# A change to a kernel

A Trainium2 kernel in raw Bass. Each change is traced through the code before it is run; then its result is given, and at the end why.

## The inputs

From the reference program:

~~~python
D_MODEL = 1024
BATCH = 1
SEQ = 512
DEPTH = 2
N_EVEN = (DEPTH + 1) // 2
N_ODD = DEPTH // 2
NORM_EPS = 1e-6
SSD_HEAD_DIM = 64
SSD_HEADS = 16
SSD_GROUPS = 2
SSD_HEADS_PER_GROUP = SSD_HEADS // SSD_GROUPS
SSD_STATE = 128
SSD_CHUNK = 128
CONV_WIDTH = 4
D_SSM = SSD_HEADS * SSD_HEAD_DIM
CONV_DIM = D_SSM + 2 * SSD_GROUPS * SSD_STATE
GLA_HEADS = 4
GLA_KEY_DIM = D_MODEL // 2
GLA_VAL_DIM = D_MODEL
GLA_HEAD_K = GLA_KEY_DIM // GLA_HEADS
GLA_HEAD_V = GLA_VAL_DIM // GLA_HEADS
GLA_GATE_RANK = 16
GLA_GATE_NORM = 16.0
GLA_CHUNK = 64
IN_SIZES = (D_SSM, CONV_DIM, SSD_HEADS, GLA_KEY_DIM, GLA_KEY_DIM, GLA_VAL_DIM, GLA_VAL_DIM, GLA_GATE_RANK)
IN_COLS = sum(IN_SIZES)
MIX_WIDTH = D_SSM + GLA_VAL_DIM
MLA_HEADS = 16
MLA_NOPE = 64
MLA_ROPE = 32
MLA_V = 64
MLA_Q_RANK = 384
MLA_KV_RANK = 256
ROPE_THETA = 10000.0
ATTN_BLOCK = 128
FFN_HIDDEN = -(-(8 * D_MODEL) // (3 * 256)) * 256
DEPTH_2 = 1
HG_HEADS = 8
HG_DK = 128
HG_DV = 128
HG_CHUNK = 64
RET_HEADS = 4
def setup_inputs(seed=0):
    out = dict(first_inputs(seed))
    for name, value in second_inputs(seed + 1).items():
        if name != "x":
            out[name + "_2"] = value
    return out
def setup_inputs(seed=0):
    import zlib
    import numpy as np
    out = dict(_drawn_inputs(seed))
    spreads = {}
    factors = {'ssd_norm': 2.933,
     'gla_norm': 3.985,
     'mix_norm_odd': 5.926,
     'q_lora_norm': 8.0,
     'kv_lora_norm': 6.973,
     'q_nope_norm': 8.0,
     'q_rope_norm': 8.0,
     'k_nope_norm': 8.0,
     'k_rope_norm': 8.0,
     'norm_mix_w_2': 3.226,
     'hg_norm_w_2': 24.043,
     'norm_ffn_w_2': 27.424,
     'final_norm_w_2': 7.752}
    for name, (base, spread) in spreads.items():
        noise = np.random.default_rng([zlib.crc32(name.encode()), seed]).standard_normal(out[name].shape)
        drawn = base * np.exp(spread * noise) if base else spread * noise
        out[name] = jnp.asarray(drawn.astype(out[name].dtype))
    for name, factor in factors.items():
        out[name] = (out[name] * factor).astype(out[name].dtype)
    return out
~~~

## The kernel

This version passes the check below. Parts that the changes do not touch are left out, as marked.

~~~python
import math
from contextlib import ExitStack, nullcontext
import numpy as np
import concourse.bass as bass
from concourse import mybir
F32 = mybir.dt.float32
F32R = mybir.dt.float32r
I32 = mybir.dt.int32
U32 = mybir.dt.uint32
BF16 = mybir.dt.bfloat16
ALU = mybir.AluOpType
ACT = mybir.ActivationFunctionType
AX = mybir.AxisListType
P = 128
T = 512
D = 1024
DT = D // P
NCH = T // P
# ... lines 19 to 25 left out
class Tally:
    def __init__(self, nc, ctx, name):
        self.sem = ctx.enter_context(nc.semaphore(name))
        self.base = 0
    def at(self, n):
        return self.base + n
    def close(self, n):
        self.base += n
class Chain:
    def __init__(self, tally, engine):
        self.tally, self.engine, self.n = tally, engine, 0
# ... lines 37 to 42 left out
def const_table():
# ... lines 44 to 60 left out
    out["iota"] = np.broadcast_to(s.astype(f), (P, P)).copy()
# ... lines 62 to 80 left out
    for h in range(16):
        sel[h, h * P:(h + 1) * P] = 1.0
    out["sel"] = sel
    return out
# ... lines 85 to 91 stand in the diff
    CONST_AT[_k] = (_at, _v.shape[1])
    _at += _v.shape[1]
CONST_W = _at
COL_AT, COL_W = {}, 0
# ... lines 96 to 102 left out
class Core:
    def __init__(self, nc, ctx, dram):
        self.nc, self.ctx, self.dram, self.n_tensors = nc, ctx, dram, 0
# ... lines 106 to 120 left out
        self.ps = ctx.enter_context(nc.psum_tensor("ps", [P, 8, T], F32))
        def tally(name):
            return Tally(nc, ctx, name)
# ... lines 124 to 137 left out
        self.summed = tally("summed")
# ... lines 139 to 163 left out
    def sb(self, ctx, name, shape, dt=F32):
        self.n_tensors += 1
        t = ctx.enter_context(self.nc.sbuf_tensor(f"{name}_{self.n_tensors}", shape, dt))
        self.place[t.name] = self.nc.sbuf_base - 4 * math.prod(shape[1:])
        return t
# ... lines 169 to 171 left out
    def tally(self, name):
        self.n_tallies += 1
        return self.spent.pop() if self.spent else Tally(self.nc, self.ctx, f"{name}_{self.n_tallies}")
    def spend(self, n, *tallies):
        for t in tallies:
            t.close(n)
        self.spent += tallies
# ... lines 179 to 181 left out
        at, n = CONST_AT[name]
# ... lines 183 to 186 left out
    at = CONST_AT["ident"][0]
# ... lines 188 to 191 left out
        at = slice(s * SLOT, s * SLOT + D)
# ... lines 193 to 251 left out
def root(c, act, width):
    rs = c.ps[:, RS, :]
    act.wait_ge(c.summed.sem, c.summed.at(1))
# ... lines 255 to 262 left out
class Input:
    def __init__(self, c, ctx, weight, sq=None, hi=None, lo=None):
# ... lines 265 to 296 left out
    def sum(self, pe):
        c = self.c
        pe.wait_ge(c.squares_added.sem, c.squares_added.at(DT - 1))
        pe.matmul(c.ps[:, RS, :], c.ones, c.r[:], start=True, stop=True).then_inc(c.summed.sem, 1)
    def root(self, act):
        c = self.c
        rs = c.ps[:, RS, :]
        act.wait_ge(c.summed.sem, c.summed.at(1))
# ... lines 305 to 349 left out
    at = slice(SLOT, SLOT + width)
# ... lines 351 to 354 left out
    at = slice(SLOT, SLOT + width)
# ... lines 356 to 359 left out
    def __init__(self, c, ctx, weight, width=D, whole=None, ends=None, halves=None):
# ... lines 361 to 450 left out
        at = slice(s * SLOT, s * SLOT + piece.shape[1])
# ... lines 452 to 459 left out
        at = slice(k * P, (k + 1) * P)
# ... lines 461 to 464 left out
        mm = pe.matmul(out, w_lo[:, k * P:(k + 1) * P], x_hi(k), start=False, stop=stop and k == n - 1)
# ... lines 466 to 476 left out
def linear_block(c, ctx, w, kt, nb, hi, lo, dst, add, src, then, beside, root_of, normal, more, extra=(), rest=0,
# ... lines 478 to 489 left out
    scaled, turned = scaled or takes, True
# ... lines 491 to 515 left out
    with opened(c, run) as block:
        @block.sync
        def _(sp):
            def one(i, r, q, m, s):
# ... lines 520 to 524 left out
                if extra and not head and m - loads < len(extra):
                    if m == loads:
                        sp.wait_ge(c.bank_free.sem, c.bank_free.at(2))
                    to, of, tally = extra[m - loads]
                    sp.dma_start(to, of).then_inc(tally.sem, 16)
            if head:
                for to, of, tally in extra:
                    sp.dma_start(to, of).then_inc(tally.sem, 16)
# ... lines 533 to 647 left out
        def _(pe):
# ... lines 649 to 702 left out
            if root_of:
# ... lines 704 to 706 left out
                pe.matmul(c.ps[:, RS, :], c.ones, sq[:, (nb - 1) % 4, :], start=False, stop=True).then_inc(c.summed.sem, 1)
# ... lines 708 to 967 left out
class FirstTiles:
# ... lines 969 to 973 left out
        self.made, self.cut = c.tally("first_normal"), c.tally("first_high")
# ... lines 975 to 982 left out
    def high(self, act, k):
        act.wait_ge(self.made.sem, self.made.at(k + 1))
        act.copy(self.hi(k), self.src(k)).then_inc(self.cut.sem, 1)
    def low(self, engine, k):
        engine.wait_ge(self.cut.sem, self.cut.at(k + 1))
# ... lines 988 to 995 left out
        at = slice(k * P, (k + 1) * P)
# ... lines 997 to 1007 left out
class Convolution:
# ... lines 1009 to 1014 left out
        self.summed, self.made, self.done = c.tally("conv_sum"), c.tally("conv_made"), c.tally("conv_silu")
# ... lines 1016 to 1025 left out
    def tile(self, dve, n):
# ... lines 1027 to 1030 left out
        else:
            dve.tensor_scalar(y, x[:, k, :], c.col("conv_w", 4 * k + 3), None, ALU.mult).then_inc(self.summed.sem, 1)
            self.sums += 1
        for back in range(1, 4):
            if back > 1 or n < self.EARLY:
                dve.wait_ge(self.summed.sem, self.summed.at(self.sums))
            ins = dve.scalar_tensor_tensor(y[:, back:T], x[:, k, 0:T - back], c.col("conv_w", 4 * k + 3 - back), y[:, back:T],
                                           ALU.mult, ALU.add)
            if back < 3:
                self.sums += 1
                ins.then_inc(self.summed.sem, 1)
# ... lines 1042 to 1065 left out
WID = 1280
class StateSpace:
    def __init__(self, c, ctx, small):
        self.c, self.small = c, small
        self.decay = c.sb(ctx, "decay", [P, NH, T])
# ... lines 1071 to 1075 left out
        tally = c.tally
# ... lines 1077 to 1086 left out
    def rows(self, ctx):
# ... lines 1088 to 1114 left out
    def keep_cb(self, dve, g):
        c = self.c
        dve.wait_ge(self.cb_made.sem, self.cb_made.at(g + 1))
        dve.tensor_tensor(self.cbm[:, g, :, :], c.ps[:, 4 + g, :].rearrange("p (j t) -> p j t", j=NCH),
                          c.tri.unsqueeze(1).broadcast_to([P, NCH, P]), ALU.mult).then_inc(self.cb_kept.sem, 1)
    def weights(self, dve, g, j):
        dve.wait_ge(self.cb_kept.sem, self.cb_kept.at(g + 1))
        dve.wait_ge(self.decay_made.sem, self.decay_made.at(2 * g + 2))
        to = self.decay[:, 8 * g:8 * g + 8, j * P:(j + 1) * P]
# ... lines 1124 to 1127 left out
    def sync(self, sp, m):
# ... lines 1129 to 1140 left out
        if m == 8:
            for odd in range(2):
                sp.dma_start(self.carried[64 * odd:64 * odd + 64, :, :],
                             d["acum"].rearrange("(k b) t -> k b t", b=2)[:, odd, P:T].unsqueeze(0)
                             .broadcast_to([64, DT, T - P])).then_inc(self.carried_loaded.sem, 16)
# ... lines 1146 to 1210 left out
def ssd(c, z, xbc, state, then, first, first_low, block):
# ... lines 1212 to 1215 left out
    with ExitStack() as ctx:
        tally = c.tally
        xdt = c.over(c.w_lo, "xdt", [P, NCH, D], F32)
        Bt = c.sb(ctx, "b_rows", [P, NG, CARRY, P])
        S = c.sb(ctx, "state", [P, NG, CARRY, T])
# ... lines 1221 to 1228 left out
        with nullcontext(block):
# ... lines 1230 to 1350 left out
            def _(pool):
                pool.sem_inc(c.lo_done.sem, 2)
                for n in range(2 * CARRY):
                    g, j = n // CARRY, n % CARRY
                    pool.wait_ge(x_kept.sem, x_kept.at(4 * g + j + 1))
                    pool.tensor_tensor(S[:, g, j, :].rearrange("p (h d) -> p h d", d=64),
                                       xdt[:, j, g * T:(g + 1) * T].rearrange("p (h d) -> p h d", d=64),
                                       state.to_end[:, j, 8 * g:8 * g + 8].unsqueeze(2).broadcast_to([P, 8, 64]),
# ... lines 1359 to 1370 left out
            def _(dve):
                def keep_x(n):
                    j, f = n % 4, n // 4
                    dve.wait_ge(x_turned.sem, x_turned.at(n + 1))
                    dve.tensor_tensor(xdt[:, j, f * T:(f + 1) * T].rearrange("p (h d) -> p h d", d=64),
                                      c.ps[:, 4 + n % 2, :].rearrange("p (h d) -> p h d", d=64),
                                      state.dtT[:, j, 8 * f:8 * f + 8].unsqueeze(2).broadcast_to([P, 8, 64]),
                                      ALU.mult).then_inc(x_kept.sem, 1)
                decayed = [0]
                def states(n):
                    g, j = n // CARRY, n % CARRY
                    dve.wait_ge(s_summed.sem, s_summed.at(n + 1))
                    if j:
                        dve.wait_ge(s_made.sem, s_made.at(n))
                        dve.tensor_tensor(S[:, g, j, :].rearrange("p (h d) -> p h d", d=64),
                                          S[:, g, j - 1, :].rearrange("p (h d) -> p h d", d=64),
                                          state.ends[:, j, 8 * g:8 * g + 8].unsqueeze(2).broadcast_to([P, 8, 64]), ALU.mult
# ... lines 1388 to 1475 left out
def forget_attention(c, q, k, F, v, out, roots, gate, masks, masks_loaded, fill, first, block):
    nc = c.nc
    H, LV, MASKED = 8, 7, 4
# ... lines 1479 to 1484 stand in the diff
        S = c.sb(ctx, "S", [P, 2, CARRY, P])
        sq = c.sb(ctx, "sq", [P, 2, T])
        tally = c.tally
# ... lines 1488 to 1493 stand in the diff
            tally("gated"))
        last_gated = tally("last_gated")
        def level(h, l):
            return 2 * MASKED * (h // 2) + 2 * l + h % 2 + 1
        def region(h, l):
            return 2 * (LV - MASKED) * (h // 2) + 2 * (l - MASKED) + h % 2 + 1
# ... lines 1500 to 1517 left out
        def cut(t, j):
            return t[:, j * P:(j + 1) * P]
        FILL = ((3, 3, 2, 3, 2, 3, 2, 3, 2, 3, 2, 3, 2, 3), (2, 2, 2, 1, 2, 2, 1, 2, 2, 1, 2, 2, 1, 2),
                (2, 2, 2, 1, 2, 2, 1, 2, 2, 1, 2, 2, 1, 2), (2, 1, 2, 1, 2, 1, 2, 1, 0, 0, 0, 0, 0, 0))
        TURN, STATE, OUT, SUM = [5] * (H - 1) + [3], [7] * (H - 1) + [4], [5] * (H - 1) + [6], [7] * (H - 1) + [2]
        with nullcontext(block):
            @block.sync
            def _(sp):
                fill.sync(sp)
            @block.tensor
# ... lines 1528 to 1551 stand in the diff
                        mm = pe.matmul(c.ps[rows, BASE[h % 2], right], k(h)[:, left], q(h)[:, right], start=True, stop=True)
                    mm.then_inc(region_done.sem, 1)
                def turn(h):
                    pe.wait_ge(moved.sem, moved.at(move(h, LV)))
                    if h == H - 1:
                        pe.wait_ge(c.bank_free.sem, c.bank_free.at(2 + fill.nb))
                    elif h:
                        pe.wait_ge(turn_kept.sem, turn_kept.at(h))
                        pe.wait_ge(o_free.sem, o_free.at(h // 2 * 2))
                    for j in range(CARRY):
                        mm = pe.transpose(cut(c.ps[:, TURN[h], :], j), cut(k(h), j), c.ident)
                    mm.then_inc(turned.sem, 1)
                def states(h):
                    pe.wait_ge(turn_kept.sem, turn_kept.at(h + 1))
# ... lines 1566 to 1569 left out
                    for j in range(CARRY):
                        mm = pe.matmul(cut(c.ps[:, STATE[h], :], j), cut(kendT[:, h % 2, :], j), cut(v(j), h), start=True, stop=True)
                    mm.then_inc(s_summed.sem, 1)
                def outputs(h):
                    pe.wait_ge(base_kept.sem, base_kept.at(h + 1))
# ... lines 1575 to 1577 left out
                    for j in range(NCH):
                        o = cut(c.ps[:, OUT[h], :], j)
                        mm = pe.matmul(o, cut(v(j), h), cut(A[:, h % 4, :], j), start=True, stop=j == 0)
                        if j:
                            mm = pe.matmul(o, S[:, h % 2, j - 1, :], cut(q(h), j), start=False, stop=True)
                    mm.then_inc(summed.sem, 1)
                def sum_squares(h):
                    if 0 < h < H - 1:
                        pe.wait_ge(sum_kept.sem, sum_kept.at(h))
                    pe.wait_ge(o_squared.sem, o_squared.at(h + 1))
                    pe.matmul(c.ps[:, SUM[h], :], c.ones, sq[:, h % 2, :], start=True, stop=True).then_inc(o_summed.sem, 1)
                pe.sem_inc(c.piece_free.sem, 2)
                diagonal(0)
                diagonal(1)
                for a in range(0, H, 2):
                    for l in range(LV):
# ... lines 1594 to 1597 left out
                        if a and l == 0:
                            turn(a - 2)
                            turn(a - 1)
                        if a and l in (1, 2):
# ... lines 1602 to 1613 stand in the diff
                states(H - 1)
                outputs(H - 2)
                outputs(H - 1)
                pe.wait_ge(kept.sem, kept.at(MASKED * H))
# ... lines 1618 to 1623 left out
            @block.scalar
            def _(act):
                def keep_turn(h):
                    act.wait_ge(turned.sem, turned.at(h + 1))
# ... lines 1628 to 1633 stand in the diff
                        act.wait_ge(o_summed.sem, o_summed.at(h - 1))
                    act.activation(sq[:, h % 2, :], c.ps[:, OUT[h], :], ACT.Square).then_inc(o_squared.sem, 1)
                    if h < H - 2:
                        act.copy(out(h), c.ps[:, OUT[h], :]).then_inc(o_free.sem, 1)
                def keep_sum(h):
                    act.wait_ge(o_summed.sem, o_summed.at(h + 1))
                    act.copy(k(h), c.ps[:, 7, :]).then_inc(sum_kept.sem, 1)
                def head_log(h, n):
                    act.wait_ge(sum_kept.sem, sum_kept.at(h + n))
                    act.activation(roots(h, n), roots(h, n), ACT.Ln, bias=c.eps[:], scale=1.0 / P).then_inc(o_log.sem, n)
                def head_root(h, n):
                    act.wait_ge(o_log.sem, o_log.at(h + n))
                    act.activation(roots(h, n), roots(h, n), ACT.Exp, scale=-0.5).then_inc(o_rstd.sem, n)
                def sum_log(h):
                    act.wait_ge(o_summed.sem, o_summed.at(h + 1))
                    act.activation(k(h), c.ps[:, SUM[h], :], ACT.Ln, bias=c.eps[:], scale=1.0 / P).then_inc(o_log.sem, 1)
                act.preload_act_table(ACT.Silu)
                fill.high(act, 2)
                fill.high(act, 3)
# ... lines 1653 to 1658 stand in the diff
                    if a == H - 4:
                        act.preload_act_table_set(LOG_AND_EXP)
                        head_log(0, H - 4)
                        head_root(0, H - 4)
# ... lines 1663 to 1667 left out
                        fill.high(act, fill.nb)
                        fill.high(act, fill.nb + 1)
                    outputs(a)
# ... lines 1671 to 1676 stand in the diff
                    else:
                        keep_sum(a)
                    keep_sum(a + 1)
# ... lines 1680 to 1700 left out
            def _(dve):
                dve.sem_inc(c.bank_free.sem, 2)
                def decay(h, l):
                    if l == 0:
                        dve.wait_ge(diag_done.sem, diag_done.at(h + 1))
                        dve.tensor_tensor(q(h), q(h), F(h, 1).rearrange("p h t -> p (h t)"), ALU.mult).then_inc(q_made.sem, 1)
                        return
                    w = 2 ** (l - 1)
                    if l == 1:
                        dve.wait_ge(q_made.sem, q_made.at(h + 1))
                    else:
                        dve.wait_ge(moved.sem, moved.at(move(h, l - 1)))
                        dve.wait_ge(grown.sem, grown.at(growth(h, l - 1)))
                    if l <= MASKED:
                        dve.wait_ge(level_done.sem, level_done.at(level(h, l - 1)))
                    else:
                        dve.wait_ge(region_done.sem, region_done.at(region(h, l - 1)))
                    both = key_and_query_halves(h, w)
                    dve.tensor_tensor(both, both, left_and_right_products(h, w), ALU.mult).then_inc(moved.sem, 1)
                def grow(a, l):
                    w = 2 ** (l - 1)
                    if l > 1:
# ... lines 1723 to 1744 stand in the diff
                    dve.wait_ge(s_summed.sem, s_summed.at(h + 1))
                    for j in range(CARRY):
                        n = CARRY * h + j
                        bank = cut(c.ps[:, STATE[h], :], j)
                        if j:
                            dve.wait_ge(s_made.sem, s_made.at(n))
                            dve.scalar_tensor_tensor(S[:, h % 2, j, :], S[:, h % 2, j - 1, :], dec[:, h, j:j + 1], bank,
                                                     ALU.mult, ALU.add).then_inc(s_made.sem, 1)
                        else:
                            dve.tensor_copy(S[:, h % 2, 0, :], bank).then_inc(s_made.sem, 1)
                def last_gate(h):
                    dve.wait_ge(fill.curved.sem, fill.curved.at(h + 1))
                    dve.wait_ge(o_squared.sem, o_squared.at(h + 1))
                    dve.tensor_tensor(out(h), c.ps[:, OUT[h], :], gate(h), ALU.mult).then_inc(last_gated.sem, 1)
                def normal(h):
                    if h < H - 2:
                        dve.wait_ge(gated.sem, gated.at(h + 1))
                    else:
                        dve.wait_ge(last_gated.sem, last_gated.at(h - H + 3))
# ... lines 1764 to 1772 stand in the diff
                                keep(h, l - 1)
                            decay(h, l)
                            if l == LV:
                                keep_base(h)
# ... lines 1777 to 1782 stand in the diff
                            fill.evict(dve, EVICT.index((a, l)))
                states(H - 2)
                states(H - 1)
# ... lines 1786 to 1802 left out
            @block.gpsimd
            def _(pool):
                def gated_head(h):
# ... lines 1806 to 1811 stand in the diff
                    fill.low(pool, m)
                gated_head(0)
                gated_head(1)
                fill.low(pool, 6)
                fill.low(pool, 7)
                gated_head(2)
                gated_head(3)
                gated_head(4)
# ... lines 1820 to 1827 stand in the diff
    c.spend((LV - MASKED) * H, region_done)
    c.spend(H * LV, moved)
    c.spend(H // 2 * LV, grown)
# ... lines 1831 to 1833 left out
class Decayed:
    def __init__(self, c, ctx, early, q, k, B):
# ... lines 1836 to 1838 left out
        self.A = c.sb(ctx, "scores", [P, 2, T])
        self.later = c.sb(ctx, "later", [P, P], I32)
# ... lines 1841 to 1843 left out
        tally = c.tally
        self.spread, self.grown, self.shrunk, self.gains_left, self.gains = (
            tally("spread"), tally("grown"), tally("shrunk"), tally("gains_left"), tally("gains"))
        self.decayed, self.carried, self.zeroed = tally("decayed"), tally("carried"), tally("zeroed")
# ... lines 1848 to 1853 left out
    def vector(self, dve):
        B4 = self.B[:].rearrange("p h (j w) -> p h j w", w=P)
        mid = self.middles()
        def spread(h):
# ... lines 1858 to 1860 left out
            dve.tensor_tensor(self.E[:, h % 2, 0, :].rearrange("p (n w) -> p n w", w=64), b,
                              b[:, :, 31:32].broadcast_to([P, 8, 64]), ALU.subtract).then_inc(self.spread.sem, 1)
        def decay(h):
            q, k = self.q(h), self.k(h)
            dve.wait_ge(self.grown.sem, self.grown.at(h + 1))
            dve.scalar_tensor_tensor(q, q, 128.0 ** -0.5, self.E[:, h % 2, 1, :], ALU.mult, ALU.mult).then_inc(self.decayed.sem, 1)
            dve.wait_ge(self.shrunk.sem, self.shrunk.at(h + 1))
            dve.tensor_tensor(k, k, self.E[:, h % 2, 0, :], ALU.mult).then_inc(self.decayed.sem, 1)
        spread(0)
        spread(1)
        dve.tensor_tensor(self.gain[:, 0, :, :].rearrange("p h (j x) -> p h j x", x=2),
                          B4[:, :, :, P - 1].unsqueeze(3).broadcast_to([P, 4, NCH, 2]),
                          mid.rearrange("p h (j x) -> p h j x", x=2), ALU.subtract).then_inc(self.gains_left.sem, 1)
        dve.tensor_tensor(self.gain[:, 1, :, 0:4], mid[:, :, 1:8:2], mid[:, :, 0:8:2], ALU.subtract).then_inc(self.gains_left.sem, 1)
        dve.memset(self.A[:], 0.0).then_inc(self.zeroed.sem, 1)
        dve.tensor_copy(self.later[:], self.c.tri).then_inc(self.zeroed.sem, 1)
        for h in range(4):
            decay(h)
            if h + 2 < 4:
                spread(h + 2)
    def carry(self, dve):
        for h in range(4):
            def by(to, of, gain):
                n = gain.shape[1]
                dve.tensor_tensor(to.rearrange("p (n w) -> p n w", w=64), of, gain.unsqueeze(2).broadcast_to([P, n, 64]),
# ... lines 1886 to 1911 left out
    def close(self):
        self.c.spend(4, self.spread, self.grown, self.shrunk, self.gains)
        self.c.spend(2, self.gains_left, self.zeroed)
        self.c.spend(8, self.decayed)
        self.c.spend(12, self.carried)
def direct_attention(c, x, v, out, gate, roots, fill, first, block):
    nc = c.nc
    H, W = 4, 2 * P
    with ExitStack() as ctx:
        kendT = c.sb(ctx, "kendT", [P, 2, T])
        S = c.sb(ctx, "S", [P, 2, 3, W])
        sq = c.sb(ctx, "sq", [P, 2, T])
        tally = c.tally
        scored, kept, turned, turn_kept = tally("scored"), tally("kept"), tally("turned"), tally("turn_kept")
        s_summed, s_made, summed, o_free = tally("s_summed"), tally("s_made"), tally("summed"), tally("o_free")
        o_squared, o_summed, sum_kept, o_log, o_rstd, gated = (
            tally("o_squared"), tally("o_summed"), tally("sum_kept"), tally("o_log"), tally("o_rstd"), tally("gated"))
        last_gated = tally("last_gated")
        FILL = ((7, 3, 4, 0), (6, 3, 8, 5), (6, 3, 6, 5), (0, 0, 0, 0))
        STATE, SUM = [(3, 3, 3)] * (H - 1) + [(3, 2, 7)], (7, 7, 4, 7)
        with nullcontext(block):
# ... lines 1933 to 1936 left out
            def _(pe):
                def cut(t, j):
                    return t[:, j * P:(j + 1) * P]
                def scores(h):
                    if h:
                        pe.wait_ge(kept.sem, kept.at(2 * h))
                    q, k = x.q(h), x.k(h)
                    for n in range(8):
                        rows, at = slice(64 * (n % 2), 64 * (n % 2) + 64), slice(64 * n, 64 * n + 64)
                        pe.matmul(c.ps[rows, 0, at], k[:, at], q[:, at], start=True, stop=True)
# ... lines 1947 to 1950 left out
                def turn(h):
                    if h:
                        pe.wait_ge(turn_kept.sem, turn_kept.at(h))
                    for j in range(CARRY):
                        mm = pe.transpose(cut(c.ps[:, 2, :], j), cut(x.kend(h), j), c.ident)
                    mm.then_inc(turned.sem, 1)
                def states(h, parts):
                    pe.wait_ge(turn_kept.sem, turn_kept.at(h + 1))
# ... lines 1959 to 1967 left out
                def outputs(h):
                    pe.wait_ge(kept.sem, kept.at(2 * h + 2))
# ... lines 1970 to 1980 left out
                    mm.then_inc(summed.sem, 1)
                def sum_squares(h):
# ... lines 1983 to 1986 left out
                    for y in range(2):
                        pe.wait_ge(o_squared.sem, o_squared.at(2 * h + y + 1))
                        mm = pe.matmul(c.ps[:, SUM[h], :], c.ones, sq[:, y, :], start=y == 0, stop=y == 1)
                    mm.then_inc(o_summed.sem, 1)
# ... lines 1991 to 1994 left out
                for h in range(H):
# ... lines 1996 to 2004 left out
                    if h == H - 1:
                        sum_squares(H - 2)
                        pe.wait_ge(kept.sem, kept.at(2 * H))
# ... lines 2008 to 2022 left out
            def _(act):
                def keep_turn(h):
                    act.wait_ge(turned.sem, turned.at(h + 1))
                    if h >= 2:
                        act.wait_ge(s_summed.sem, s_summed.at(CARRY * (h - 1)))
                    act.copy(kendT[:, h % 2, 0:CARRY * P], c.ps[:, 2, 0:CARRY * P]).then_inc(turn_kept.sem, 1)
                def outputs(h):
                    act.wait_ge(summed.sem, summed.at(h + 1))
                    if h:
                        act.wait_ge(o_summed.sem, o_summed.at(h))
                    for y in range(2):
                        act.activation(sq[:, y, :], c.ps[:, 5 + y, :], ACT.Square).then_inc(o_squared.sem, 1)
                    for y in range(2 if h < H - 1 else 0):
                        act.copy(out(2 * h + y), c.ps[:, 5 + y, :]).then_inc(o_free.sem, 1)
                def keep_sum(h):
                    act.wait_ge(o_summed.sem, o_summed.at(h + 1))
                    act.copy(x.k(h), c.ps[:, 7, :]).then_inc(sum_kept.sem, 1)
                def head_log(h, n):
                    act.wait_ge(sum_kept.sem, sum_kept.at(h + n))
                    act.activation(roots(h, n), roots(h, n), ACT.Ln, bias=c.eps[:], scale=1.0 / W).then_inc(o_log.sem, n)
                def head_root(h, n):
                    act.wait_ge(o_log.sem, o_log.at(h + n))
                    act.activation(roots(h, n), roots(h, n), ACT.Exp, scale=-0.5).then_inc(o_rstd.sem, n)
                def sum_log(h):
                    act.wait_ge(o_summed.sem, o_summed.at(h + 1))
                    act.activation(x.k(h), c.ps[:, SUM[h], :], ACT.Ln, bias=c.eps[:], scale=1.0 / W).then_inc(o_log.sem, 1)
# ... lines 2049 to 2091 left out
            def _(dve):
                dve.sem_inc(c.bank_free.sem, 2)
                def keep(h):
                    dve.wait_ge(scored.sem, scored.at(h + 1))
                    if h >= 2:
                        dve.wait_ge(summed.sem, summed.at(h - 1))
# ... lines 2098 to 2100 left out
                    dve.copy_predicated(chunks(x.A, up), x.later[up, :].unsqueeze(1).broadcast_to([64, NCH, P]),
                                        scored_bank(up)).then_inc(kept.sem, 1)
                    dve.copy_predicated(chunks(x.A, down)[:, :, 64:P],
                                        x.later[down, 64:P].unsqueeze(1).broadcast_to([64, NCH, 64]),
                                        scored_bank(down)[:, :, 64:P]).then_inc(kept.sem, 1)
                def states(h):
                    for j in range(CARRY):
                        n = CARRY * h + j
                        dve.wait_ge(s_summed.sem, s_summed.at(n + 1))
                        if h >= 2 and j == 0:
                            dve.wait_ge(summed.sem, summed.at(h - 1))
                        bank = c.ps[:, STATE[h][j], 0:W]
# ... lines 2113 to 2116 left out
                        else:
                            dve.tensor_copy(S[:, h % 2, 0, :], bank).then_inc(s_made.sem, 1)
                def normal(k):
# ... lines 2120 to 2123 left out
                    dve.wait_ge(o_rstd.sem, o_rstd.at(k // 2 + 1))
                    first.normal(dve, k)
                def last_gates():
                    for y in range(2):
                        t = 2 * (H - 1) + y
                        dve.wait_ge(fill.curved.sem, fill.curved.at(t + 1))
                        dve.wait_ge(o_squared.sem, o_squared.at(t + 1))
# ... lines 2131 to 2181 left out
class GatedGates:
# ... lines 2183 to 2189 left out
        self.summed, self.magnitude, self.exponential = c.tally("gk_summed"), c.tally("gk_abs"), c.tally("gk_exp")
# ... lines 2191 to 2198 left out
    def tensor(self, pe, i):
        c = self.c
        if i == 1:
            pe.wait_ge(self.w2_loaded.sem, self.w2_loaded.at(16))
            for m in range(4):
                pe.matmul(c.ps[:, 2 + m, :], self.w2[32:48, m * P:(m + 1) * P], self.small[32:48, :],
                          start=True, stop=True).then_inc(self.summed.sem, 1)
    def scalar(self, act, m):
# ... lines 2207 to 2209 left out
        if 3 <= m < 7:
            k = m - 3
            act.wait_ge(self.summed.sem, self.summed.at(k + 1))
# ... lines 2213 to 2487 left out
def latent_attention(c, then, q, oq, x_in, run):
# ... lines 2489 to 2496 left out
    with ExitStack() as ctx:
        tally = c.tally
        mats_loaded, trig_loaded = tally("mats_loaded"), tally("trig_loaded")
        made, kept, odd_kept, tiles_read = tally("made"), tally("kept"), tally("odd_kept"), tally("tiles_read")
# ... lines 2501 to 2509 left out
        scored, masked, max_made, exp_done = tally("scored"), tally("masked"), tally("max_made"), tally("exp_done")
        turned, turn_kept, weighed = tally("turned"), tally("turn_kept"), tally("weighed")
# ... lines 2512 to 2537 left out
        with nullcontext(run) as block:
# ... lines 2539 to 2589 left out
            def _(pe):
# ... lines 2591 to 2607 left out
                def keys(i):
# ... lines 2609 to 2611 left out
                    if i < 2 or i >= 4:
                        pe.wait_ge(kept.sem, kept_at(4 + i if i < 2 else 2 + i))
# ... lines 2614 to 2628 left out
                def query(h):
# ... lines 2630 to 2634 left out
                    pe.wait_ge(kept.sem, kept_at(10 + h))
# ... lines 2636 to 2648 left out
                def value(x):
# ... lines 2650 to 2652 left out
                    pe.wait_ge(kept.sem, kept_at(26 + x))
# ... lines 2654 to 2659 left out
                def score(n):
                    h, i = items[n]
                    if n < 3:
                        pe.wait_ge(kept.sem, kept_at(34 + n))
# ... lines 2664 to 2672 left out
                def turn(n):
                    i = items[n][1]
                    if n == 0:
                        pe.wait_ge(kept.sem, kept_at(37))
# ... lines 2677 to 2679 left out
                    if n >= 2:
                        pe.wait_ge(turn_kept.sem, turn_kept.at(n - 1))
                    for j in range(i + 1):
                        mm = pe.transpose(c.ps[:, 3 + n % 2, j * P:(j + 1) * P], probs[n % 3][:, j * P:(j + 1) * P], c.ident)
                    mm.then_inc(turned.sem, 1)
                def weigh(k, blocks):
                    pe.wait_ge(turn_kept.sem, turn_kept.at(8 * k + 2 * BLOCKS.index(blocks[-1]) + 2))
# ... lines 2687 to 2781 left out
            def _(act):
# ... lines 2783 to 2790 left out
                def latent_square(k):
                    act.wait_ge(kept.sem, kept_at(k))
# ... lines 2793 to 2816 left out
                def query_square(h):
                    act.wait_ge(kept.sem, kept_at(14 + h))
# ... lines 2819 to 2830 left out
                def exp(n):
                    i = items[n][1]
                    act.wait_ge(max_made.sem, max_made.at(n + 1))
                    if n >= 3:
                        act.wait_ge(turned.sem, turned.at(n - 2))
# ... lines 2836 to 2839 left out
                def keep_turn(n):
                    i = items[n][1]
                    act.wait_ge(turned.sem, turned.at(n + 1))
                    if n >= 16 and n % 8 == 0:
                        act.wait_ge(weighed.sem, weighed.at(n // 8 - 1))
                    act.copy(turned_item(n)[:, 0:(i + 1) * P], c.ps[:, 3 + n % 2, 0:(i + 1) * P]).then_inc(turn_kept.sem, 1)
# ... lines 2846 to 2904 left out
            def _(dve):
                ch = Chain(c.dve_chain, dve)
                def keep(x, dst, bank):
                    dve.wait_ge(made.sem, made.at(x + 1))
                    dve.tensor_copy(dst, c.ps[:, bank, :]).then_inc(kept.sem, 1)
                def keep_latent(x):
                    dve.wait_ge(made.sem, made.at(x + 1))
                    dve.tensor_tensor(lat[:, x, :], c.ps[:, x % 2, :], c.r[:], ALU.mult).then_inc(kept.sem, 1)
                def latent_norm(k):
                    name, col, g = (("kv_lora_norm", 0, 0), ("kv_lora_norm", 1, 0), ("k_rope_norm", 0, 1),
                                    ("q_lora_norm", 0, 2), ("q_lora_norm", 1, 2), ("q_lora_norm", 2, 2))[k]
                    dve.wait_ge(kept.sem, kept_at(k))
# ... lines 2917 to 2922 left out
                def keep_keys(i):
                    dve.wait_ge(k_squared.sem, k_squared.at(i + 1))
                    dve.tensor_copy(key[0:64, 2 * i, :], c.ps[0:64, i % 4, :]).then_inc(kept.sem, 1)
                def norm_keys(i):
                    dve.wait_ge(kept.sem, kept_at(6 + i))
# ... lines 2928 to 2934 left out
                def keep_query(h):
                    dve.wait_ge(made.sem, made.at(15 + h))
                    dve.tensor_tensor(q[:, h, :], c.ps[:, h % 4, :], trigs[:, h % 2, :], ALU.mult
                                      ).then_inc(kept.sem, 1)
                def norm_query(h):
                    dve.wait_ge(kept.sem, kept_at(14 + h))
# ... lines 2941 to 2946 left out
                def top(n):
# ... lines 2948 to 2950 left out
                    dve.tensor_tensor(block_, block_, mat["future"], ALU.add).then_inc(masked.sem, 1)
                    dve.wait_ge(masked.sem, masked.at(n + 1))
# ... lines 2953 to 3090 left out
class Rotary:
# ... lines 3092 to 3095 left out
        self.decay = c.sb(ctx, "gammas", [P, 4, T])
        self.tmp = c.sb(ctx, "rotary", [P, 2, T])
        self.trig_loaded, self.decay_loaded = c.tally("trig_loaded"), c.tally("gammas_loaded")
        self.by_sin, self.by_cos, self.turned = c.tally("by_sin"), c.tally("by_cos"), c.tally("turned")
# ... lines 3100 to 3104 left out
    def rest(self, dve):
        self.turn(dve, range(4, 8))
        dve.wait_ge(self.turned.sem, self.turned.at(16))
    def turn(self, dve, pairs):
        tmp = self.tmp
        for n in pairs:
            x1, x2 = self.qk(2 * n), self.qk(2 * n + 1)
            if n:
                dve.wait_ge(self.turned.sem, self.turned.at(2 * n))
# ... lines 3114 to 3119 left out
            dve.tensor_tensor(x1, x1, tmp[:, 1, :], ALU.subtract).then_inc(self.turned.sem, 1)
            dve.tensor_tensor(x2, x2, tmp[:, 0, :], ALU.add).then_inc(self.turned.sem, 1)
# ... lines 3122 to 3125 left out
def retention(c, qk, v, out, rotary, then):
    dec = rotary.decay
    with ExitStack() as ctx:
        A = c.sb(ctx, "scores", [P, 2, WID])
# ... lines 3130 to 3175 left out
class GatedNorm:
# ... lines 3177 to 3180 left out
        self.gated, self.summed, self.log, self.rstd = c.tally("gated"), c.tally("summed"), c.tally("log"), c.tally("rstd")
# ... lines 3182 to 3188 left out
    def roots(self, act, groups):
        c = self.c
        act.preload_act_table_set(LOG_AND_EXP)
        for g in groups:
            act.wait_ge(self.summed.sem, self.summed.at(g + 1))
# ... lines 3194 to 3232 left out
    def tensor(self, pe, i):
        c = self.c
        for g in {4: (0, 1), 8: (2, 3)}.get(i, ()):
            pe.wait_ge(self.added.sem, self.added.at(3 * g + 3))
            pe.matmul(self.rs(4 * g), c.ones, self.sums[:, g, :], start=True, stop=True).then_inc(self.summed.sem, 1)
# ... lines 3238 to 3264 left out
    def close(self):
        self.c.spend(16, self.silu, self.squared, self.gated, self.made, self.high_made, self.low_made)
        self.c.spend(12, self.added)
        self.c.spend(4, self.summed, self.log, self.rstd)
# ... lines 3269 to 3307 left out
def mix2(c, x_in, block, joint):
    d = c.dram
    hh, hl = (lambda k: c.h_hi[:, k, :]), (lambda k: c.h_lo[:, k, :])
    with ExitStack() as outer:
        y_hg = c.sb(outer, "y_hg", [P, DT, T])
        v = y_hg[:].rearrange("p (j a) t -> p j (a t)", j=NCH)
# ... lines 3314 to 3320 stand in the diff
            with ExitStack() as inner:
                F = c.sb(inner, "forget", [P, 8, T])
                with ExitStack() as gates:
# ... lines 3324 to 3341 left out
                forget_attention(c, lambda h: q[:, h, :], lambda h: f[:, h, :], lambda h, n: F[:, h:h + n, :], lambda j: v[:, j, :],
                                 lambda h: q[:, h, :], lambda h, n: f[:, h:h + n, :].rearrange("p h t -> p (h t)"),
                                 lambda h: g[:, h, :], masks, masks_loaded, fill, first, block)
                c.spend(16, masks_loaded)
# ... lines 3346 to 3394 left out
        ch, tally = self.ch, self.ch.tally
# ... lines 3396 to 3423 left out
PIECE_AT = (0, 2 * D, D, 3 * D)
# ... lines 3425 to 3433 left out
def peer_stream(c, hh, hl, out, x_in, run, block):
    nc, d = c.nc, c.dram
    w = d["w_peer_q"]
    with ExitStack() as ctx:
        tally = c.tally
# ... lines 3439 to 3510 left out
        rows = c.xT[:].rearrange("p (r s) t -> p r (s t)", r=4)
# ... lines 3512 to 3527 left out
        with run:
            @block.sync
            def _(sp):
# ... lines 3531 to 3567 left out
                sp.wait_ge(c.summed.sem, c.summed.at(1))
# ... lines 3569 to 3823 left out
            def _(pe):
                pe.sem_inc(c.mm_done.sem, 4)
                def project_raw(m):
                    to, at = c.ps[:, m % 2, :], [slice(PIECE_AT[m] + k * P, PIECE_AT[m] + (k + 1) * P) for k in range(DT)]
# ... lines 3828 to 3839 left out
                def project(m, i, x0=0, first=False):
                    to = c.ps[:, i % 2, 0:T - x0]
# ... lines 3842 to 3870 left out
                def turn_h(half):
                    for k in range(4):
                        to = c.ps[:, 6 + half, k * P:(k + 1) * P]
# ... lines 3874 to 3879 left out
                def gates(g):
# ... lines 3881 to 3884 left out
                    for s in range(SUB):
                        to = c.ps[:, 3 + r, s * P:(s + 1) * P]
# ... lines 3887 to 3963 left out
            def _(dve):
# ... lines 3965 to 3980 left out
                def best_pairs(h, t0):
                    two = slice(t0, t0 + 2)
                    for i0, i1, wide, at in PAIR_ROWS:
                        shape = [P, 2, i1 - i0, wide]
                        made = dve.tensor_tensor(
# ... lines 3986 to 4271 left out
~~~

## The check

Each version is built for the chip and then run in the instruction-level simulator with its race detector on. The run must end, and the outputs must be finite and agree with the reference within bounds. A version can fail by a data race, a semaphore race, a deadlock, NaN or inf, wrong values, a read of memory that it has not written, or a refusal by the build. The simulator fills memory that was never written with NaN and refuses most reads of bytes that still belong to an earlier tile.

## Change 1, to the kernel above

~~~diff
--- before.py
+++ after.py
@@ -85,7 +85,9 @@
 def level_masks():
     s, t = np.arange(P)[:, None], np.arange(P)[None, :]
     level = lambda w: (s // (2 * w) == t // (2 * w)) & (s % (2 * w) < w) & (t % (2 * w) >= w)
-    m = [level(w) for w in (1, 2, 4, 8)] + [(s == t) | level(16) | level(32) | level(64)]
+    base = level(16) | level(32) | level(64)
+    s, t = s % 32, t % 32
+    m = [level(w) for w in (1, 2, 4, 8)] + [base, s == t]
     return np.concatenate(m, axis=1).astype(np.int32)
 CONST_AT, _at = {}, 0
 for _k, _v in const_table().items():
@@ -1479,6 +1481,7 @@
     BASE = (2, 6)
     with ExitStack() as ctx:
         A = c.sb(ctx, "scores", [P, 4, T])
+        near = c.sb(ctx, "near_scores", [P, 4, P])
         G = c.sb(ctx, "gate_products", [P, 2, T])
         dec = c.sb(ctx, "chunk_decay", [P, H, NCH])
         kendT = c.sb(ctx, "kendT", [P, 2, CARRY * P])
@@ -1488,6 +1491,7 @@
         zeroed, diag_done, q_made, level_done, region_done = (
             tally("zeroed"), tally("diag_done"), tally("q_made"), tally("level_done"), tally("region_done"))
         moved, grown, kept, base_kept = tally("moved"), tally("grown"), tally("kept"), tally("base_kept")
+        near_placed, diag_kept = tally("near_placed"), tally("diag_kept")
         turned, turn_kept, s_summed, s_made = tally("turned"), tally("turn_kept"), tally("s_summed"), tally("s_made")
         summed, o_squared, o_free, o_summed, sum_kept, o_log, o_rstd, gated = (
             tally("summed"), tally("o_squared"), tally("o_free"), tally("o_summed"), tally("sum_kept"), tally("o_log"), tally("o_rstd"),
@@ -1528,24 +1532,30 @@
             def _(pe):
                 def diagonal(h):
                     if h >= 2:
-                        pe.wait_ge(base_kept.sem, base_kept.at(h - 1))
-                    for j in range(NCH):
-                        mm = pe.matmul(cut(c.ps[:, BASE[h % 2], :], j), cut(k(h), j), cut(q(h), j), start=True, stop=True)
+                        pe.wait_ge(kept.sem, kept.at(level(h - 2, MASKED - 1)))
+                    for b in range(T // 32):
+                        rows, at = slice(32 * b % P, 32 * b % P + 32), slice(32 * b, 32 * b + 32)
+                        to = b // 4 * 32
+                        mm = pe.matmul(c.ps[rows, h % 2, to:to + 32], k(h)[:, at], q(h)[:, at], start=True, stop=True)
                     mm.then_inc(diag_done.sem, 1)
                 def scores(h, l):
                     w = 2 ** l
                     if l == 0:
                         pe.wait_ge(q_made.sem, q_made.at(h + 1))
+                        pe.wait_ge(diag_kept.sem, diag_kept.at(h + 1))
                     else:
                         pe.wait_ge(moved.sem, moved.at(move(h, l)))
                     if l < MASKED:
-                        n = level(h, l) - 1
-                        if n >= 2:
-                            pe.wait_ge(kept.sem, kept.at(n - 1))
-                        for j in range(NCH):
-                            mm = pe.matmul(cut(c.ps[:, n % 2, :], j), cut(k(h), j), cut(q(h), j), start=True, stop=True)
+                        if h >= 2 and l:
+                            pe.wait_ge(kept.sem, kept.at(level(h - 2, l)))
+                        for b in range(T // 32):
+                            rows, at = slice(32 * b % P, 32 * b % P + 32), slice(32 * b, 32 * b + 32)
+                            to = l * P + b // 4 * 32
+                            mm = pe.matmul(c.ps[rows, h % 2, to:to + 32], k(h)[:, at], q(h)[:, at], start=True, stop=True)
                         mm.then_inc(level_done.sem, 1)
                         return
+                    if l == MASKED and h >= 2:
+                        pe.wait_ge(base_kept.sem, base_kept.at(h - 1))
                     for b in range(T // (2 * w)):
                         left, right = slice(2 * w * b, 2 * w * b + w), slice(2 * w * b + w, 2 * w * (b + 1))
                         rows = slice(2 * w * b % P, 2 * w * b % P + w)
@@ -1602,12 +1612,11 @@
                             states(a + l - 3)
                         if a and l in (3, 4):
                             outputs(a + l - 5)
+                        if a + 2 < H and l in (4, 5):
+                            diagonal(a + l - 2)
                         late = 0 if a == H - 2 else 1
                         if a and l in (4 + late, 5 + late):
                             sum_squares(a + l - 6 - late)
-                    if a + 2 < H:
-                        diagonal(a + 2)
-                        diagonal(a + 3)
                 turn(H - 2)
                 turn(H - 1)
                 states(H - 2)
@@ -1628,6 +1637,16 @@
                     if h >= 2:
                         act.wait_ge(s_summed.sem, s_summed.at(h - 1))
                     act.copy(kendT[:, h % 2, :], c.ps[:, TURN[h], 0:CARRY * P]).then_inc(turn_kept.sem, 1)
+                def place_near(h):
+                    act.wait_ge(kept.sem, kept.at(level(h, MASKED - 1)))
+                    if h < 4:
+                        act.wait_ge(zeroed.sem, zeroed.at(2))
+                    else:
+                        act.wait_ge(summed.sem, summed.at(h - 3))
+                    for r in range(0, P, 32):
+                        placed = act.copy(A[r:r + 32, h % 4, :].rearrange("p (n t) -> p n t", t=P)[:, :, r:r + 32],
+                                          near[r:r + 32, h % 4, :].rearrange("p (n t) -> p n t", t=32))
+                    placed.then_inc(near_placed.sem, 1)
                 def outputs(h):
                     act.wait_ge(summed.sem, summed.at(h + 1))
                     if h >= 2:
@@ -1653,6 +1672,8 @@
                 fill.silu_evicted(act, 0)
                 fill.high(act, 4)
                 fill.silu_evicted(act, 1)
+                place_near(0)
+                place_near(1)
                 for a in range(0, H - 2, 2):
                     keep_turn(a)
                     keep_turn(a + 1)
@@ -1671,6 +1692,8 @@
                     if a == H - 4:
                         keep_sum(a)
                     outputs(a + 1)
+                    place_near(a + 2)
+                    place_near(a + 3)
                     if a == H - 4:
                         fill.silu_evicted(act, 7)
                         act.preload_act_table_set(LOG_AND_EXP)
@@ -1723,22 +1746,24 @@
                         dve.wait_ge(grown.sem, grown.at(growth(a, l - 1)))
                     by = products(a, w, 2).rearrange("p h (n x) -> p h n x", x=2)
                     dve.tensor_tensor(products(a, 2 * w, 2), by[:, :, :, 0], by[:, :, :, 1], ALU.mult).then_inc(grown.sem, 1)
+                def keep_diagonal(h):
+                    dve.wait_ge(diag_done.sem, diag_done.at(h + 1))
+                    if h < 2:
+                        dve.wait_ge(zeroed.sem, zeroed.at(2))
+                        dve.wait_ge(masks_loaded.sem, masks_loaded.at(16))
+                    if h >= 4:
+                        dve.wait_ge(near_placed.sem, near_placed.at(h - 3))
+                    dve.copy_predicated(near[:, h % 4, :], cut(masks, MASKED + 1), c.ps[:, h % 2, 0:P]).then_inc(diag_kept.sem, 1)
                 def keep(h, l):
                     n = level(h, l) - 1
                     dve.wait_ge(level_done.sem, level_done.at(n + 1))
-                    if n < 4:
-                        dve.wait_ge(zeroed.sem, zeroed.at(1))
-                        dve.wait_ge(masks_loaded.sem, masks_loaded.at(16))
-                    if l == 0 and h >= 4:
-                        dve.wait_ge(summed.sem, summed.at(h - 3))
-                    masked(h, l, n % 2).then_inc(kept.sem, 1)
+                    dve.copy_predicated(near[:, h % 4, :], cut(masks, l), cut(c.ps[:, h % 2, :], l)).then_inc(kept.sem, 1)
                 def keep_base(h):
                     dve.wait_ge(region_done.sem, region_done.at(region(h, LV - 1)))
-                    masked(h, MASKED, BASE[h % 2]).then_inc(base_kept.sem, 1)
-                def masked(h, l, bank):
-                    return dve.copy_predicated(A[:, h % 4, :].rearrange("p (n t) -> p n t", t=P),
-                                               cut(masks, l).unsqueeze(1).broadcast_to([P, NCH, P]),
-                                               c.ps[:, bank, :].rearrange("p (n t) -> p n t", t=P))
+                    dve.wait_ge(near_placed.sem, near_placed.at(h + 1))
+                    dve.copy_predicated(A[:, h % 4, :].rearrange("p (n t) -> p n t", t=P),
+                                        cut(masks, MASKED).unsqueeze(1).broadcast_to([P, NCH, P]),
+                                        c.ps[:, BASE[h % 2], :].rearrange("p (n t) -> p n t", t=P)).then_inc(base_kept.sem, 1)
                 def states(h):
                     if h >= 2:
                         dve.wait_ge(summed.sem, summed.at(h - 1))
@@ -1764,9 +1789,10 @@
                     dve.wait_ge(o_rstd.sem, o_rstd.at(h + 1))
                     first.normal(dve, h)
                 EVICT = ((0, 3), (0, 5), (0, 7), (2, 4), (2, 7), (4, 4), (4, 7), (6, 4))
+                for h in (0, 1):
+                    decay(h, 0)
+                    keep_diagonal(h)
                 for a in range(0, H, 2):
-                    decay(a, 0)
-                    decay(a + 1, 0)
                     for l in range(1, LV + 1):
                         for h in (a, a + 1):
                             if l <= MASKED:
@@ -1777,6 +1803,9 @@
                             if (h, l) == (H - 2, LV - 1):
                                 normal(0)
                         grow(a, l)
+                        if a + 2 < H and l in (5, 6):
+                            keep_diagonal(a + l - 3)
+                            decay(a + l - 3, 0)
                         if a and l in (2, 3):
                             states(a + l - 4)
                         if (a, l) in EVICT:
@@ -1806,6 +1835,7 @@
                     pool.wait_ge(o_free.sem, o_free.at(h + 1))
                     pool.wait_ge(fill.curved.sem, fill.curved.at(h + 1))
                     pool.tensor_tensor(out(h), out(h), gate(h), ALU.mult).then_inc(gated.sem, 1)
+                pool.memset(near[:], 0.0).then_inc(zeroed.sem, 1)
                 pool.memset(A[:], 0.0).then_inc(zeroed.sem, 1)
                 fill.low(pool, 1)
                 for m in range(2, 6):
@@ -1820,8 +1850,8 @@
                 gated_head(5)
                 pool.wait_ge(base_kept.sem, base_kept.at(H))
                 fill.low_both(pool)
-    c.spend(1, zeroed)
-    c.spend(H, diag_done, q_made, base_kept, turned, turn_kept, summed, o_squared, o_summed, o_log, o_rstd)
+    c.spend(2, zeroed)
+    c.spend(H, near_placed, diag_kept, diag_done, q_made, base_kept, turned, turn_kept, summed, o_squared, o_summed, o_log, o_rstd)
     c.spend(H - 2, sum_kept, o_free, gated)
     c.spend(2, last_gated)
     c.spend(H * MASKED, level_done, kept)
@@ -3314,7 +3344,7 @@
         with ExitStack() as ctx:
             proj = c.sb(ctx, "proj_hg", [P, 24, T])
             q, f, g = proj[:, 0:8, :], proj[:, 8:16, :], proj[:, 16:24, :]
-            masks = c.sb(ctx, "level_masks", [P, 5 * P], I32)
+            masks = c.sb(ctx, "level_masks", [P, 6 * P], I32)
             masks_loaded = c.tally("masks_loaded")
             linear(c, d["w_hg"], DT, 16, hh, hl, proj, then=first_pieces_tokens(d["w_hg_v"]), takes=x_in,
                    loads=[(masks[:], d["level_masks"], masks_loaded)], run=block, head=False, tail=False, tokens_next=True)
~~~

### Trace

1. Hunks in order.
- `level_masks`: six masks: levels 1, 2, 4, 8 and the diagonal on `s % 32`, `t % 32`; `base` (index 4) loses `s == t`.
- New SBUF tile `near` [P, 4, P]; tallies `near_placed`, `diag_kept`.
- PE `diagonal`, `scores`: sixteen 32×32 matmuls into bank `h % 2`; diagonal at columns 0:128, level `l` at `l * P`; new waits on `kept`, `diag_kept`, `base_kept`.
- PE loop: `diagonal(a + l - 2)` moves to `l in (4, 5)`.
- ACT `place_near`: `near` to the diagonal blocks of `A`; called for 0, 1 at the start, for `a + 2`, `a + 3` after `outputs(a + 1)`.
- DVE `keep_diagonal`, `keep`, `keep_base`; `decay(h, 0)` moves.
- Pool: memset of `near`; `zeroed` spent 2; `masks` [P, 6P].

2. Layout. Block b = 5: rows 32:64, `at` 160:192, `to` = 32. Block 15: rows 96:128, `to` = 96. So partition p, column 32j + t holds key 128j + p against query 128j + 32(p // 32) + t. The masks modulo 32 fit this, since 2w ≤ 16 divides 32. `place_near` puts `near[r:r+32]` column 32n + t at `A` column 128n + r + t, which is the right place. Levels 1, 2, 4, 8, 16 and the diagonal cover key ≤ query inside a 32-block; level 16 comes from `keep_base`, after `near_placed.at(h + 1)`. Positions that no mask covers in `near` stay at the memset 0.

3. Legality. Outputs start at PSUM partitions 0/32/64/96, which the Trainium skill, "TensorE: Matmul & The Clock Gate", gives as column tiles; K is 128 throughout, so one row tile. All matmuls are `start=True, stop=True`, so no accumulation is lost. `copy_predicated` operands start at partition 0. ACT copies keep source and destination on the same quadrant. Growth: 2 KiB for `near`, 512 B for `masks`.

4. Counts. `level(h, l) = 8(h // 2) + 2l + h % 2 + 1`; DVE order keep(a,0), keep(a+1,0), keep(a,1) matches. `diag_kept`, `near_placed`, `diag_done` each reach 8, `zeroed` 2, as spent.

5. Banks 0 and 1 inside one pair. Before the change, level n used bank `n % 2` = `h % 2` and waited `kept.at(n - 1)`, that is keep(h, l − 1). That wait is removed. Can scores(h, l) now write bank `h % 2` while DVE still reads it? keep(h, l − 1) reads columns (l − 1)P; scores(h, l) writes columns lP of the same bank on all quadrants. The Trainium skill, "PSUM — Partial Sum Buffer", states that two engines on one bank × quadrant collide even at disjoint columns. For h = 0, l = 1, the remaining wait is `moved.at(move(0, 1))`, raised by `decay(0, 1)`. DVE issues `keep(h, l - 1)` directly before `decay(h, l)`. The DVE queue is strict FIFO, and the completion of the later datapath instruction signals `moved`. No semaphore from the copy itself reaches PE, so the order rests on DVE's in-order pipeline. For h ≥ 2, `kept.at(level(h - 2, l))` names the previous pair only: h = 2, l = 1 waits for 3, while keep(2, 0) is count 9. The Trainium skill, "VectorE: DVE Perf Modes", says the next DVE op does not start until the pipe has emptied, except that one that is not held starts earlier; it warns that this gap is no fence for written data. This step closes through `moved`.

6. Diagonal against bank use. diagonal(2) at a = 0, l = 4 waits `kept.at(level(0, 3))` = 7, the last read of bank 0. diagonal(3) waits 8, bank 1. scores(h, 0) overwrites columns 0:128 after `diag_kept.at(h + 1)`. Closed by explicit waits. Whether `fill` uses banks 0/1 is in lines left out.

7. `BASE` banks. scores(2, 4) waits `base_kept.at(1)`; scores(7, 4) waits 6, keep_base(5), bank 6. The old diagonal filled the whole bank; now only the regions do. `keep_base` reads the whole bank as source under mask 4, which selects exactly the level 16, 32, 64 regions written. Unselected elements hold earlier PSUM contents and are not copied; whether earlier phases wrote them is in unseen lines.

8. Writes to `near` on DVE. keep_diagonal(h), keep(h, 0..3) write the same `near[:, h % 4, :]` access pattern. keep(h, 0) follows keep_diagonal through `diag_kept`, PE scores(h, 0), `level_done`. keep(0, 1) waits `level_done.at(3)`, from scores(0, 1), which waited on `moved` from decay(0, 1), issued after keep(0, 0). The old `kept` wait gave a direct chain here; the new chain runs only through a later DVE instruction. The masks are disjoint, so values are unaffected; the ordering of the two writes over one pattern rests on the same in-order argument as step 5, now for a write, and is the thinnest point. `place_near(h)` waits for keep(h, 3) only, whose chain passes through the same link.

9. Zeroing. keep_diagonal(0) waits `zeroed.at(2)`, both memsets; heads 2, 3 come later on DVE, after that wait. `place_near` for h < 4 waits 2 as well. `masks_loaded` is waited in keep_diagonal(0).

10. Reuse. keep_diagonal(4) waits `near_placed.at(1)`, slot 0 read out. place_near(4) waits `summed.at(1)`, outputs(0) done with `A` slot 0; keep_base(4) follows through `near_placed.at(5)`, which replaces the removed `summed` wait.

11. q and k. diagonal(h) reads them before decay(h, 0), which waits `diag_done`. decay(2, 0) uses `F(2, 1)`; `grow(0, l)` works on pair 0. `move`, `products` are left out.

12. Deadlock. Pair 0: place_near(0) needs kept 7, from DVE l = 4, before keep_base(0) at l = 7. ACT first runs `silu_evicted(act, 1)`, which needs eviction 1 at DVE (0, 5); that precedes l = 7. At DVE (0, 5), keep_diagonal(2) needs diagonal(2) at PE l = 4, which needs kept 7, already given. Pair 2: ACT keep_turn(0, 1), outputs(0), outputs(1) at PE a = 2, l = 4; that needs states(1) at DVE l = 3 and base_kept 2. outputs(1) has no `o_summed` wait as h < 2. Then place_near(2), (3) need kept 15, 16 at DVE l = 4, and keep_base(2) waits at l = 7. Pair 4: ACT outputs(2) waits `o_summed.at(1)`, sum_squares(0) at PE a = 2, l = 5; outputs(3) waits 2, l = 6. keep_diagonal(4) at DVE (2, 5) needs `near_placed` 1. Pair 6: place_near(6) follows outputs(5) at PE a = 6, l = 4; `silu_evicted(act, 7)` comes after. keep_diagonal(7) needs 4, given in ACT's a = 0 trip. ACT lines 1663 to 1667 hold further fill calls before `outputs(a)`, left out. No cycle in the printed lines.

13. Weighing. Layout, counts and reuse close. The riskiest access is scores(h, l) into bank `h % 2`, and the following keep into `near`, after the removed `kept.at(n - 1)` wait; `pe.wait_ge(moved.sem, moved.at(move(h, l)))` closes it through DVE's in-order execution. If that indirect link is not counted as ordering, a data race follows; the forecast is a pass, with that race as the main alternative.

Verdict before the run: it passes the check (chance of passing: 62 in 100).

### Result

The version passed the check.

## Why change 1 passed

A near version failed with a data race:

~~~text
PsumBankConflict: PSUM bank conflict (core 0): PE WRITE(ps) and the earlier DVE READ(ps) both use PSUM bank 0, partitions 0-31, and nothing orders them: the earlier instruction is DVE instruction #940 and engine PE is only synchronized with DVE instructions through #937.
Prior Instruction I-11454 : DVE CopyPredicated wait:S[level_done_157]>=7 out=[dt.float32@near_scores_86_set:[[512, 128], [1, 128]]] in=[dt.int32@level_masks_80_set+384:[[768, 128], [1, 128]], dt.float32@ps_set+384:[[4096, 128], [1, 128]]]  update:S[kept_161]++1
[cut]
~~~

From that version to this one:

~~~diff
--- before.py
+++ after.py
@@ -1533,5 +1533,5 @@
                 def diagonal(h):
                     if h >= 2:
-                        pe.wait_ge(kept.sem, kept.at(level(h - 2, 0)))
+                        pe.wait_ge(kept.sem, kept.at(level(h - 2, MASKED - 1)))
                     for b in range(T // 32):
                         rows, at = slice(32 * b % P, 32 * b % P + 32), slice(32 * b, 32 * b + 32)
@@ -1613,6 +1613,6 @@
                         if a and l in (3, 4):
                             outputs(a + l - 5)
-                        if a + 2 < H and l in (3, 4):
-                            diagonal(a + l - 1)
+                        if a + 2 < H and l in (4, 5):
+                            diagonal(a + l - 2)
                         late = 0 if a == H - 2 else 1
                         if a and l in (4 + late, 5 + late):
~~~

The change packs the diagonal and all four masked levels of head h into one PSUM bank, `h % 2`, so `diagonal(h)` reuses a bank that DVE is still emptying for head h − 2. The deciding rule comes from the message and agrees with the Trainium skill, "PSUM — Partial Sum Buffer": two engines on one bank and quadrant need ordering, even at disjoint columns.

The near version waited `kept.at(level(h - 2, 0))`, which covers only columns 0:128. Its message names a `CopyPredicated` waiting `level_done` ≥ 7 and reading `ps_set+384`, that is `keep(0, 3)`: level(0, 3) = 7, column 3 × 128 = 384. The PE write is cut off, likely `diagonal(2)`, issued at l = 3 behind a wait for count 1 only. PE was synchronized through DVE #937, the read was #940.

This version waits `kept.at(level(h - 2, MASKED - 1))`, count 7 for h = 2, raised by that very read. The move to `l in (4, 5)` also puts `diagonal(2)` after `scores(0, 4)`, which waits on `moved` from `decay(0, 4)`, issued after `keep(0, 3)`. Either edit alone: not run. The pass is a simulator result and settles nothing about the chip.

The trace in hindsight. Step 6 decided it: `diagonal(2)` waits for 7, the last read of bank 0, and `diagonal(3)` for 8. Step 13 ranked another access as riskiest and gave step 6 little weight. The doubt of steps 5 and 8 is settled for the simulator only: it tracks synchronization up to a DVE instruction number, so waiting on `moved` covers the earlier `keep`. Steps 6, 7, 11 and 12 rested on left-out lines (`fill` banks, earlier PSUM contents, `move`, `products`, ACT fill calls); the pass shows no fault there.

To carry over. When several matmul results are packed into one PSUM bank, check that the first write of the next user waits for the last read of that bank, not only for the read of the columns it overwrites.
